# A change to a kernel

A Trainium2 kernel in raw Bass for eight cores. Each change is traced through the code before it is run; then its result is given, and at the end why.

## The inputs

From the reference program:

~~~python
D_MODEL = 1024
BATCH = 32
SEQ = 256
DEPTH = 2
DEC_BATCH = 4
DEC_SEQ = 2048
PAST_LEN = 256
GRID_W = 64
POOL_WIDTH = D_MODEL // 4
POOL_GROUPS = 4
POOL_GROUP_DIM = POOL_WIDTH // POOL_GROUPS
POOL_WINDOWS = (2, 4, 8, 16)
HY_WIDTH = D_MODEL // 4
HY_ORDER = 2
HY_DIRS = 2
HY_BANDS = 16
HY_EMB = 1 + 2 * HY_BANDS
HY_FFN = 64
HY_SHORT = 3
HY_TARGET = 1e-2
HY_FAST = 0.3
HY_SLOW = 1.5
NA_HEAD_DIM = 64
NA_WIDTH = D_MODEL // 2
NA_HEADS = NA_WIDTH // NA_HEAD_DIM
NA_MAX_KH = 8
NA_KW = 16
MIX_WIDTH = POOL_WIDTH + HY_WIDTH + NA_WIDTH
IN_WIDTH = POOL_WIDTH + (HY_ORDER + 1) * HY_WIDTH + 3 * NA_WIDTH
D_FF = 4 * D_MODEL
N_MOD = 6
NORM_EPS = 1e-6
Q_BLOCK = 128
def setup_inputs(seed: int = 0) -> dict:
    key = jax.random.key(seed)
    ks = jax.random.split(key, 32)
    f32 = jnp.float32
    D = D_MODEL
    def nrm(k, shape, scale):
        return scale * jax.random.normal(k, shape, f32)
    return {
        "x_prompt": nrm(ks[0], (BATCH, SEQ, D), 1.0),
        "x_sample": nrm(ks[1], (DEC_BATCH, DEC_SEQ, D), 1.0),
        "cache_k": nrm(ks[2], (DEC_BATCH, DEPTH, PAST_LEN, NA_HEADS, NA_HEAD_DIM), 1.0),
        "cache_v": nrm(ks[3], (DEC_BATCH, DEPTH, PAST_LEN, NA_HEADS, NA_HEAD_DIM), 1.0),
        "c": nrm(ks[4], (DEC_BATCH, D), 1.0),
        "c_ctx": nrm(ks[5], (D,), 1.0),
        "norm1_g": 1.0 + nrm(ks[6], (DEPTH, D), 0.02),
        "norm2_g": 1.0 + nrm(ks[7], (DEPTH, D), 0.02),
        "w_mod": nrm(ks[8], (DEPTH, D, N_MOD * D), 0.5 * D ** -0.5),
        "b_mod": nrm(ks[9], (DEPTH, N_MOD * D), 0.01),
        "w_in": nrm(ks[10], (DEPTH, D, IN_WIDTH), D ** -0.5),
        "pool_w": nrm(ks[11], (DEPTH, POOL_GROUPS, POOL_GROUP_DIM, POOL_GROUP_DIM), POOL_GROUP_DIM ** -0.5),
        "pool_scale": 1.0 + nrm(ks[12], (DEPTH, POOL_WIDTH), 0.1),
        "hy_conv_w": nrm(ks[13], (DEPTH, HY_SHORT, (HY_ORDER + 1) * HY_WIDTH), HY_SHORT ** -0.5),
        "hy_conv_b": nrm(ks[14], (DEPTH, (HY_ORDER + 1) * HY_WIDTH), 0.01),
        "hy_f1_w": nrm(ks[15], (DEPTH, HY_EMB, HY_FFN), 2.0 * HY_EMB ** -0.5),
        "hy_f1_b": nrm(ks[16], (DEPTH, HY_FFN), 0.1),
        "hy_f1_freq": 1.0 + nrm(ks[17], (DEPTH, HY_FFN), 0.1),
        "hy_f2_w": nrm(ks[18], (DEPTH, HY_FFN, HY_FFN), 2.0 * HY_FFN ** -0.5),
        "hy_f2_b": nrm(ks[19], (DEPTH, HY_FFN), 0.1),
        "hy_f2_freq": 1.0 + nrm(ks[20], (DEPTH, HY_FFN), 0.1),
        "hy_f3_w": nrm(ks[21], (DEPTH, HY_FFN, HY_DIRS * HY_ORDER * HY_WIDTH), HY_FFN ** -0.5),
        "hy_bias": nrm(ks[22], (DEPTH, HY_ORDER, HY_WIDTH), 0.1),
        "q_norm_g": 1.0 + nrm(ks[23], (DEPTH, NA_HEAD_DIM), 0.02),
        "k_norm_g": 1.0 + nrm(ks[24], (DEPTH, NA_HEAD_DIM), 0.02),
        "rel_bias": nrm(ks[25], (DEPTH, NA_HEADS, 2 * NA_MAX_KH - 1, 2 * NA_KW - 1), 0.1),
        "w_out": nrm(ks[26], (DEPTH, MIX_WIDTH, D), MIX_WIDTH ** -0.5),
        "w_up": nrm(ks[27], (DEPTH, D, D_FF), D ** -0.5),
        "w_down": nrm(ks[28], (DEPTH, D_FF, D), D_FF ** -0.5),
    }
~~~

## The kernel

This version passes the check below. Parts that the changes do not touch are left out, as marked.

~~~python
import numpy as np
import ml_dtypes
import concourse.bass as bass
import concourse.mybir as mybir
from concourse.bass_utils import run_bass_kernel_spmd
F32 = mybir.dt.float32
BF16 = mybir.dt.bfloat16
ALU = mybir.AluOpType
AF = mybir.ActivationFunctionType
AX = mybir.AxisListType
NPBF = ml_dtypes.bfloat16
D = 1024
NT = 2048
NTILE = 16
NCH = 8
# ... lines 16 to 19 left out
PI_C = 3.14159
MAGIC = 12582912.0
TWO_PI = 6.283185307179586
C_N1G, C_N2G, C_BMOD, C_PSC, C_CW, C_CB, C_HB = 0, 8, 16, 64, 66, 84, 90
PL = 94
C_COND = 2 * PL
C_FLAG = C_COND + 8
C_EPS = C_FLAG + 1
C_TAU0 = C_EPS + 1
C_SGN = C_TAU0 + 16
NV = C_SGN + 1
class Arena:
# ... lines 32 to 53 left out
    def s(self, name, shape, dt):
        t = self._alloc(name, shape, dt, self.cur)
        self.cur += self._bytes(shape, dt)
        assert self.cur <= self.TOP, f"SBUF overflow at {name}: {self.cur}"
        return t
    def reset(self, to=None):
        self.cur = self.persist if to is None else to
    def at(self, name, shape, dt, off):
        return self._alloc(name, shape, dt, off)
    def mark(self):
        return self.cur
# ... lines 65 to 80 left out
    def at(self, n):
        return self.base + n
def build_nc():
# ... lines 84 to 86 left out
    x_in = din("x_in", [NT, D])
# ... lines 88 to 104 left out
    wn_d = din("wn", [128, 16, 128], BF16)
# ... lines 106 to 118 left out
    pe, act, dve, pool, sp = nc.tensor, nc.scalar, nc.vector, nc.gpsimd, nc.sync
    A = Arena(nc)
    psS0 = nc.alloc_psum_tensor("psS0", [128, 1024], F32)
    psS1 = nc.alloc_psum_tensor("psS1", [128, 1024], F32)
    psO = nc.alloc_psum_tensor("psO", [128, 512], F32)
    psG = nc.alloc_psum_tensor("psG", [128, 1024], F32)
    psT = nc.alloc_psum_tensor("psT", [128, 1024], BF16)
    BANKS = [psG[:, 0:512], psG[:, 512:1024], psO[:, :], psS0[:, 0:512], psS0[:, 512:1024],
             psS1[:, 0:512], psS1[:, 512:1024]]
    smallt = A.p("small", [128, NV], F32)
    sfilt = A.p("sfilt", [128, 4], F32)
    silu_c = A.p("silu_c", [128, 8], BF16)
    identb = A.p("identb", [128, 128], BF16)
    identf = A.p("identf", [128, 128], F32)
# ... lines 133 to 135 left out
    nw = A.p("nw", [128, 2, 12], F32)
    PRE_X = A.mark()
    xT = A.p("xT", [128, NCH, NT], F32)
    HT_OFF = A.mark()
    hT = A.p("hT", [128, NCH, NT], BF16)
    WN = A.p("wnext", [128, 8, 768], BF16)
    def sm(col, n=1):
        return smallt[:, col:col + n]
    eps_ap = sm(C_EPS)
    sigs = {}
    def sig(name):
        if name not in sigs:
            sigs[name] = Sig(nc, name)
        return sigs[name]
    def closes(**counts):
        for name, n in counts.items():
            sigs[name].base += n
# ... lines 153 to 166 left out
    sp.dma_start(out=smallt[:, :], in_=small).then_inc(const_ld.h, 16)
    sp.dma_start(out=sfilt[:, :], in_=sfilt_d).then_inc(const_ld.h, 16)
    sp.dma_start(out=identb[:, :], in_=identb_d).then_inc(const_ld.h, 16)
    sp.dma_start(out=identf[:, :], in_=identf_d).then_inc(const_ld.h, 16)
    sp.dma_start(out=onesm[:, :], in_=onesm_d).then_inc(const_ld.h, 16)
# ... lines 172 to 175 left out
    def wsrc(src, r0, r1, c0, c1):
        return src[r0:r1, c0:c1].rearrange("(k p) c -> p k c", p=128)
    wn_ld = sig("wn_ld")
    def pool_prefetch(kind, l, hh=0, parts=(0, 1, 2)):
        if kind == "pool":
            pool.dma_start(out=WN[:, :, 0:256], in_=wsrc(w_in[l], 0, D, 0, 256)).then_inc(wn_ld.h, 16)
            return 1
        if kind == "attn":
            for part in parts:
                c0 = 1024 + part * 512 + hh * 256
                pool.dma_start(out=WN[:, :, part * 256:(part + 1) * 256],
                               in_=wsrc(w_in[l], 0, D, c0, c0 + 256)).then_inc(wn_ld.h, 16)
            return len(parts)
        pool.dma_start(out=WN[:, :, :], in_=wsrc(w_in[l], 0, D, 256, 1024)).then_inc(wn_ld.h, 16)
        return 1
    ada_mm = sig("ada_mm")
    pm = BANKS[6]
    def pe_ada(wmt, j0, ncols, silu_c):
        for jc in range(ncols):
            for k in range(8):
                m = pe.matmul(pm[:, j0 + jc:j0 + jc + 1], lhsT=wmt[:, k, jc * 128:(jc + 1) * 128],
                              rhs=silu_c[:, k:k + 1], start=(k == 0), stop=(k == 7))
        m.then_inc(ada_mm.h, 1)
    NADA = 6
# ... lines 200 to 236 stand in the diff
        wm_ld = [sig("wm_ld0"), sig("wm_ld1")]
# ... lines 238 to 254 stand in the diff
        def sp_prog():
            sp.dma_start(out=zT[:, :], in_=zT_d).then_inc(flt_ld.h, 16)
            for l in range(2):
                sp.dma_start(out=w1[:, l * 64:(l + 1) * 64], in_=f1_w[l]).then_inc(flt_ld.h, 16)
            sp.wait_ge(w2_zero.h, w2_zero.at(1))
# ... lines 260 to 265 stand in the diff
                sp.dma_start(out=ring[n % NR][:, :, :],
                             in_=fwd_d[n % 16].rearrange("p (s f) -> p s f", s=16)).then_inc(fw_ld[n % NR].h, 16)
            def store(n):
                l, j, ri = n // 16, n % 16 // 2, n % 2
                sp.wait_ge(kst_done.h, kst_done.at(2 * n + 2))
                for o in range(2):
# ... lines 272 to 294 stand in the diff
        def pool_prog():
            def slab(sl):
                if sl >= 2:
# ... lines 298 to 314 stand in the diff
                if n >= 2:
                    pool.wait_ge(kh_st[n % 2].h, kh_st[n % 2].at(32 * (n // 2)))
                pool.tensor_tensor(out=kst[n % 2][:, 0, :], in0=ke[:, :], in1=ko[:, :],
                                   op=ALU.add).then_inc(kst_done.h, 1)
                pool.tensor_tensor(out=kst[n % 2][:, 1, :], in0=ke[:, :], in1=ko[:, :],
                                   op=ALU.subtract).then_inc(kst_done.h, 1)
            return n_wn
        def pe_prog():
            def ada(sl):
                if sl == 0:
# ... lines 325 to 340 stand in the diff
                    pe.wait_ge(wnt_ld.h, wnt_ld.at(16))
                if g == 16:
                    pe.wait_ge(rnf_done.h, rnf_done.at(2))
                pe.wait_ge(abs_done.h, abs_done.at(g + 1))
                for cb in range(2):
# ... lines 346 to 351 stand in the diff
                for par in range(2):
                    ev, mm = ((ke_ev, ke_mm), (ko_ev, ko_mm))[par]
                    if n >= 1:
# ... lines 355 to 556 stand in the diff
        n_wn = pool_prog()
        pe_prog()
# ... lines 559 to 565 stand in the diff
                          op=ALU.add).then_inc(mod_sum.h, 1)
        mod_sum.base += 1
    def ada_scale(l, which):
        cg, cs = ((C_N1G, 8), (C_N2G, 32))[which]
        dve.wait_ge(mod_sum.h, mod_sum.base)
        dve.scalar_tensor_tensor(out=modA[:, l, which * 8:(which + 1) * 8], in0=modv[:, l, cs:cs + 8],
                                 scalar=1.0, in1=sm(l * PL + cg, 8), op0=ALU.add, op1=ALU.mult)
    mod_sum = sig("mod_sum")
    sqa_done, sqd_done, ssq_mm, ln_done, rstd_done, xs_done, hn_done = (
        sig("sqa_done"), sig("sqd_done"), sig("ssq_mm"), sig("ln_done"), sig("rstd_done"), sig("xs_done"),
        sig("hn_done"))
    def norm_scratch(where=None):
        o = A.mark() if where is None else where
        rstd = [A.at(f"rstd{i}", [128, 512], F32, o + 2048 * i) for i in range(2)]
        tmpn = [A.at(f"tmpn{i}", [128, 512], F32, o + 4096 + 2048 * i) for i in range(2)]
        if where is None:
            A.reset(o + 8192)
        return rstd, tmpn
    def act_squares(b, ks, ready=None):
        bs = slice(b * 512, (b + 1) * 512)
        for k in ks:
            if ready is not None:
                act.wait_ge(ready[0], ready[1] + k)
            i = act.activation(out=hT[:, k, bs], in_=xT[:, k, bs], func=AF.Square)
        i.then_inc(sqa_done.h, 1)
    def dve_squares(b, ks):
        bs = slice(b * 512, (b + 1) * 512)
        for k in ks:
            i = dve.tensor_tensor(out=hT[:, k, bs], in0=xT[:, k, bs], in1=xT[:, k, bs], op=ALU.mult)
        i.then_inc(sqd_done.h, 1)
    def pe_ssq(b, bank):
        for k in range(8):
            m = pe.matmul(bank, lhsT=onesm[:, :], rhs=hT[:, k, b * 512:(b + 1) * 512], start=(k == 0), stop=(k == 7))
        m.then_inc(ssq_mm.h, 1)
    def act_rstd(b, bank, rstd):
        act.wait_ge(ssq_mm.h, ssq_mm.at(b + 1))
        if b >= 2:
            act.wait_ge(xs_done.h, xs_done.at(8 * (b - 1)))
        act.activation(out=rstd[b % 2][:, :], in_=bank, func=AF.Ln, bias=eps_ap).then_inc(ln_done.h, 1)
        act.wait_ge(ln_done.h, ln_done.at(b + 1))
        act.activation(out=rstd[b % 2][:, :], in_=rstd[b % 2][:, :], func=AF.Exp, scale=-0.5).then_inc(rstd_done.h, 1)
    def dve_scale(l, which, b, rstd, tmpn):
        bs = slice(b * 512, (b + 1) * 512)
        dve.wait_ge(rstd_done.h, rstd_done.at(b + 1))
        for k in range(8):
            n = b * 8 + k
            if n >= 2:
                dve.wait_ge(hn_done.h, hn_done.at(n - 1))
            dve.scalar_tensor_tensor(out=tmpn[n % 2][:, :], in0=xT[:, k, bs],
                                     scalar=modA[:, l, which * 8 + k:which * 8 + k + 1], in1=rstd[b % 2][:, :],
                                     op0=ALU.mult, op1=ALU.mult).then_inc(xs_done.h, 1)
    def act_shift(l, which, b, k, tmpn):
        n = b * 8 + k
        c = 24 * which + k
        act.wait_ge(xs_done.h, xs_done.at(n + 1))
        act.activation(out=hT[:, k, b * 512:(b + 1) * 512], in_=tmpn[n % 2][:, :], func=AF.Identity,
                       bias=modv[:, l, c:c + 1]).then_inc(hn_done.h, 1)
    def norm_closes(n_sqd):
        closes(sqa_done=4, sqd_done=n_sqd, ssq_mm=4, ln_done=4, rstd_done=4, xs_done=32, hn_done=32)
# ... lines 625 to 640 left out
    def dve_wout(l, gate_col):
        for n in range(32):
            dc, b = n // 4, n % 4
            bs = slice(b * 512, (b + 1) * 512)
# ... lines 645 to 654 left out
    def sp_attn_tables(l, hh, tables):
        ebt, _, gkrow, gtmp = tables
        sp.dma_start(out=gkrow[:, :], in_=gqk[l, :, 512:768]).then_inc(sig("gk_ld").h, 16)
        sp.dma_start(out=gtmp[:, :], in_=gcol[l]).then_inc(sig("gt_ld").h, 16)
# ... lines 659 to 665 left out
    def pool_phase(l):
# ... lines 667 to 729 left out
        def act_prog():
# ... lines 731 to 738 left out
            for n in range(8):
                b, gp = n // 2, n % 2
                act.wait_ge(yp_mm.h, yp_mm.at(n + 1))
                act.activation(out=ypT[:, gp, b * 512:(b + 1) * 512], in_=BANKS[n % 4], func=AF.Identity,
                               scale=sm(lo + C_PSC + gp)).then_inc(yp_ev.h, 1)
# ... lines 744 to 758 left out
        closes(apool_ld=16, wblk_zero=1, wblk_ld=64, pup_mm=16, pup_ev0=8, pup_ev1=8, band_mm=16, band_ev0=8,
               band_ev1=8, yp_mm=8, yp_ev=8, wn_ld=16 * n_wn)
        stage_barrier()
        return ypT, tables
    def attn_phase(l, hh, ypT, tables):
# ... lines 764 to 790 left out
        def bc64(t, first, n, width):
            a_ = t[:, :]
# ... lines 793 to 817 left out
        def pool_qkv():
# ... lines 819 to 823 left out
            def half(q):
# ... lines 825 to 844 left out
        def pe_qkv():
# ... lines 846 to 868 left out
            def tr(i):
# ... lines 870 to 874 left out
                for c in range(2):
                    m = pe.transpose(out=QTB[:, c * 128:(c + 1) * 128], in_=qkb[i % 3][:, c * 128:(c + 1) * 128],
                                     identity=identb[:, :])
# ... lines 878 to 897 left out
        def act_qkv():
# ... lines 899 to 905 left out
            def kt(i):
# ... lines 907 to 909 left out
                act.activation(out=KT[:, :, i * 128:(i + 1) * 128],
                               in_=KTB.rearrange("p (c t) -> p c t", c=2), func=AF.Identity,
                               scale=gprod[:, 0:1]).then_inc(kt_done.h, 1)
# ... lines 913 to 984 left out
        closes(ebt_ld0=16, ebt_ld1=16, ebt_ld2=16, ebt_ld3=16, gk_ld=16, gt_ld=16, kc_ld=16, vc_ld=16, kc_tr=1,
               kct_done=2, qk_mm=16, v_mm=16, gprod_done=1, v_ev=16, va_done=16, ss_done=16, rs_done=16,
               sq_done=16, qkb_done=16, knr_done=16, kn_done=16, q_tr=16, k_tr=16, qt_done=16, kt_done=16,
               v_st0=96, v_st1=80, v_st2=80, k_st0=96, k_st1=80, k_st2=80, ln_ss=16, eb_exp=16, ada_mm=NHALF)
        for s_ in wm_ld:
# ... lines 990 to 1130 left out
        closes(kz_zero=6, kz_done=80, sc_mm=80, sc_exp=80, bm_done=64, pv_mm=64, rcp_done=16, yt_done=16)
# ... lines 1132 to 1168 left out
        closes(y_tr=8, y_ev0=4, y_ev1=4)
# ... lines 1170 to 1173 left out
    def hyena_phase(l, ynaT):
# ... lines 1175 to 1183 left out
        sp.dma_start(out=tab[:, 0, :, :], in_=tab_d[0].rearrange("p (a m) -> p a m", a=8)).then_inc(tab_ld.h, 16)
        sp.dma_start(out=tab[:, 1, :, :], in_=tab_d[1].rearrange("p (a m) -> p a m", a=8)).then_inc(tab_ld.h, 16)
        mark = A.mark()
# ... lines 1187 to 1234 left out
        closes(hu_mm=24, hu_ev=48, cv_step=18, cv_done=6)
# ... lines 1236 to 1255 left out
        EB = [BANKS[0], BANKS[1], BANKS[2], psT[:, :].bitcast(F32)]
        OB = [BANKS[3], BANKS[4], BANKS[5], BANKS[6]]
# ... lines 1258 to 1264 left out
        u_done = sig("u_done")
# ... lines 1266 to 1279 left out
            def filters(o, j):
                n = o * 8 + j
                if n >= NKB:
                    sp.wait_ge(uv_done.h, uv_done.at(n - NKB + 1))
                sp.dma_start(out=kb[n % NKB][:, :, :, :],
                             in_=khat[l, o, j].rearrange("p (s r c) -> p s r c", s=2, r=2)
                             ).then_inc(kb_ld[n % NKB].h, 16)
# ... lines 1287 to 1379 left out
        def dve_fft():
            def gate_sum(o, par, n):
                cc, tb = n // 2, n % 2
                G = o * 8 + par * 4 + n
# ... lines 1384 to 1387 left out
            for o in range(2):
# ... lines 1389 to 1425 left out
                for n in range(4):
                    G = o * 8 + n
# ... lines 1428 to 1466 left out
        closes(z_tr=16, z_ev0=8, z_ev1=8, f_mm=16, od_ev=16, xpm_done=16, u_done=16, uv_done=16, y_done=16, pm_done=32,
               ie_mm=16, io_mm=32, gst_done=16, ze_new=8, zo_new=8)
# ... lines 1469 to 1481 left out
        rstd, tmpn = norm_scratch()
# ... lines 1483 to 1488 left out
        QB = [BANKS[4], BANKS[5]]
# ... lines 1490 to 1519 left out
            def slab(q):
                if q >= 2:
                    pool.wait_ge(ada_mm.h, ada_mm.at(q - 1))
                pool.dma_start(out=wms[q % 2][:, :, :],
                               in_=wsrc(w_mod[l + 1], 0, D, q * 512, (q + 1) * 512)).then_inc(wms_ld[q % 2].h, 16)
# ... lines 1525 to 1557 left out
            def ada(q):
                if q == 6:
                    pe.wait_ge(mod_sum.h, mod_sum.at(1))
                pe.wait_ge(wms_ld[q % 2].h, wms_ld[q % 2].at(16 * (q // 2 + 1)))
                pe_ada(wms[q % 2], q * 4, 4, silu_c)
            def ssq(b, nth_norm):
                pe.wait_ge(sqa_done.h, sqa_done.at(nth_norm * 4 + b + 1))
                if b >= 2:
                    pe.wait_ge(ln_done.h, ln_done.at(nth_norm * 4 + b - 1))
                elif nth_norm:
                    pe.wait_ge(ln_done.h, ln_done.at(b + 3))
                pe_ssq(b, QB[b % 2])
# ... lines 1570 to 1624 left out
            def squares(b):
                act_squares(b, range(8), (x_upd.h, x_upd.at(8 * b + 1)))
# ... lines 1627 to 1705 left out
        closes(up_mm=128, relu_done=128, act_done=128, dn_mm=128, xm_upd=128, wn_ld=16 * n_wn, ada_mm=NSLAB,
               wo_mm=32, x_upd=32)
        for s_ in wms_ld:
# ... lines 1709 to 1784 left out
    decay = np.exp(-t * deltas[None, :]).astype(np.float32)
# ... lines 1786 to 1789 left out
    wn = (pos < L).astype(np.float32).reshape(16, 128).T
    wn = np.repeat(wn[:, :, None], 128, axis=2)
    tau0 = (pos % L != 0).astype(np.float32).reshape(16, 128).T
    return zT, np.ascontiguousarray(dec), np.ascontiguousarray(wn), np.ascontiguousarray(tau0)
def _pool_consts(L, nblk):
    T = L * nblk
    out = np.zeros((128, 4, 3, 4, 128), np.float32)
    tl = np.arange(L)
    for g, wd in enumerate((2, 4, 8, 16)):
# ... lines 1799 to 1843 left out
        zT, dec, wn, tau0 = _hyena_consts(L, nblk)
# ... lines 1845 to 1931 left out
~~~

## The check

Each version is built for the chip and then run in the instruction-level simulator with its race detector on. The run must end, and the outputs must be finite and agree with the reference within bounds. A version can fail by a data race, a semaphore race, a deadlock, NaN or inf, wrong values, a read of memory that it has not written, or a refusal by the build. The simulator fills memory that was never written with NaN and refuses most reads of bytes that still belong to an earlier tile.

## Change 1, to the kernel above

~~~diff
--- before.py
+++ after.py
@@ -200,37 +200,38 @@
     def prologue():
         X0 = PRE_X
         A.reset()
-        adt = [A.at("ad0", [128, 2, 16, 512], BF16, X0), A.s("ad1", [128, 2, 16, 512], BF16)]
+        adt = [A.at("ad0", [128, 2, 16, 512], BF16, HT_OFF), A.s("ad1", [128, 2, 16, 512], BF16)]
+        tmp = A.at("tmp", [128, NT], F32, HT_OFF)
+        h1 = A.at("h1", [128, NT], F32, HT_OFF + 8192)
+        NKD = 4
+        kdr = [A.at(f"kdr{i}", [128, 1024], BF16, X0 + 2048 * i) for i in range(NKD)]
+        absk = [A.at(f"absk{i}", [128, 1024], BF16, X0 + 8192 + 2048 * i) for i in range(2)]
+        wn = A.at("wn", [128, 16, 128], BF16, X0 + 12288)
+        rnf = A.at("rnf", [128, 1024], F32, X0 + 16384)
+        wab = [A.at(f"wab{i}", [128, 512], F32, X0 + 20480 + 2048 * i) for i in range(2)]
+        w3 = [A.at(f"w3{i}", [128, 1024], BF16, X0 + 24576 + 2048 * i) for i in range(2)]
+        h2m = A.at("h2m", [128, 1024], BF16, X0 + 28672)
         decay = A.at("decay", [128, 16, 256], F32, X0 + 32768)
         zT = A.at("zT", [33, NT], F32, X0 + 49152)
-        wn = A.at("wn", [128, 16, 128], BF16, X0 + 49152)
         pre = A.at("pre", [128, NT], F32, X0 + 57344)
-        absk = [A.at(f"absk{i}", [128, 1024], BF16, X0 + 57344 + 2048 * i) for i in range(2)]
-        u12 = [A.at(f"u12{i}", [128, 2, 512], BF16, X0 + 57344 + 4096 + 2048 * i) for i in range(2)]
-        tmp = A.at("tmp", [128, NT], F32, HT_OFF)
-        h1 = A.at("h1", [128, NT], F32, HT_OFF + 8192)
-        kd = A.at("kd", [128, 16, 1024], BF16, HT_OFF)
-        NR = 5
+        ws = [[A.at(f"ws{l}_{i}", [128, 512], BF16, X0 + 49152 + 5120 * l + 1024 * i) for i in range(5)]
+              for l in range(2)]
+        NR, NX = 5, 3
         ring = [A.s(f"fw{i}", [128, 16, 128], BF16) for i in range(NR)]
         rstd, tmpn = norm_scratch(A.mark())
         wm = [A.s(f"wm{i}", [128, 8, 512], BF16) for i in range(2)]
-        rnf_off = A.mark()
-        rnf = A.s("rnf", [128, 1024], F32)
-        rn = A.s("rn", [128, 4, 512], BF16)
+        xst = [A.s(f"xst{i}", [128, D], F32) for i in range(NX)]
         ke = A.s("ke", [128, 512], F32)
         ko = A.s("ko", [128, 512], F32)
         kst = [A.s(f"kst{i}", [128, 2, 512], F32) for i in range(2)]
-        h2_off = A.mark()
         h2 = A.s("h2", [128, NT], BF16)
-        xst = [A.at("xst0", [128, D], F32, rnf_off), A.at("xst1", [128, D], F32, h2_off)]
-        w3 = [A.s(f"w3{i}", [128, 1024], BF16) for i in range(2)]
         w1 = A.s("w1", [33, 128], F32)
         w2 = A.s("w2", [128, 128], F32)
         sigm = A.s("sigm", [128, 8], F32)
-        fb = A.s("fb", [128, 2], F32)
-        SB = [BANKS[0], BANKS[1]]
+        fb = A.s("fb", [128, 5], F32)
+        SB = [BANKS[0], BANKS[1], BANKS[2], BANKS[3]]
         EB, OB = BANKS[0], BANKS[1]
-        KB = [BANKS[4], BANKS[5]]
+        KB = [BANKS[3], BANKS[4], BANKS[5]]
         NB = [BANKS[2], psT[:, :].bitcast(F32)]
         XB = [BANKS[3], BANKS[4]]
         QB = [BANKS[2], BANKS[5]]
@@ -238,17 +239,23 @@
         flt_ld, w3_ld, wnt_ld, dec_ld = sig("flt_ld"), sig("w3_ld"), sig("wnt_ld"), sig("dec_ld")
         fw_ld = [sig(f"fw_ld{i}") for i in range(NR)]
         kh_st = [sig("kh_st0"), sig("kh_st1")]
-        x_ld = [sig(f"x_ld{i}") for i in range(2)]
+        x_ld = [sig(f"x_ld{i}") for i in range(NX)]
         sg_done, silu_done, w2_zero, w3_zero = sig("sg_done"), sig("silu_done"), sig("w2_zero"), sig("w3_zero")
         sine_mm, sine_pre, sine_dve, sine_red, h_done = (
             sig("sine_mm"), sig("sine_pre"), sig("sine_dve"), sig("sine_red"), sig("h_done"))
         fb_done, kd_mm, kd_ev, abs_done, kn_mm = (
             sig("fb_done"), sig("kd_mm"), sig("kd_ev"), sig("abs_done"), sig("kn_mm"))
-        rnf_done, rn_done, u_done, ad_done, ad_sub = (
+        rnf_done, rn_done, wab_done, wpm_done, wfb_done = (
             sig("rnf_done"), sig("rn_done"), sig("u_done"), sig("ad_done"), sig("ad_sub"))
+        hm_copy, hm_done = sig("hm_copy"), sig("hm_done")
         ke_mm, ko_mm, ke_ev, ko_ev, kst_done, mod_done = (
             sig("ke_mm"), sig("ko_mm"), sig("ke_ev"), sig("ko_ev"), sig("kst_done"), sig("mod_done"))
         x_tr, x_ev0, x_ev1 = sig("x_tr"), sig("x_ev0"), sig("x_ev1")
+        def first(l, t, half):
+            return 2 * (l * 16 + t) + half
+        def second(l, t, half):
+            return 64 + first(l, t, half)
+        X_AT = 4
         def tokens(tile):
             a_ = h2[:, 256 * (tile % 8) + tile // 8:256 * (tile % 8) + tile // 8 + 1]
             return bass.AP(tensor=a_.tensor, offset=a_.offset, ap=[[a_.ap[0][0], 128], [2, 128]])
@@ -260,6 +267,7 @@
             for l in range(2):
                 sp.dma_start(out=w2[l * 64:(l + 1) * 64, l * 64:(l + 1) * 64], in_=f2_w[l]).then_inc(flt_ld.h, 16)
             sp.dma_start(out=decay[:, :, :], in_=decay_d).then_inc(dec_ld.h, 16)
+            sp.dma_start(out=wn[:, :, :], in_=wn_d).then_inc(wnt_ld.h, 16)
             def table(n):
                 if n >= NR:
                     sp.wait_ge(ko_mm.h, ko_mm.at(n - NR + 1))
@@ -272,23 +280,18 @@
                     sp.dma_start(out=khat[l, o, j].rearrange("p (s r c) -> p s r c", s=2, r=2)[:, :, ri, :],
                                  in_=kst[n % 2][:, :, o * 256:(o + 1) * 256]).then_inc(kh_st[n % 2].h, 16)
             def x_tile(i):
-                if i == 0:
-                    sp.wait_ge(ad_done.h, ad_done.at(32))
-                if i >= 2:
-                    sp.wait_ge(x_tr.h, x_tr.at(2 * (i - 1)))
-                sp.dma_start(out=xst[i % 2][:, :], in_=x_in[i * 128:(i + 1) * 128, :]).then_inc(x_ld[i % 2].h, 16)
+                if i >= NX:
+                    sp.wait_ge(x_tr.h, x_tr.at(2 * (i - NX + 1)))
+                sp.dma_start(out=xst[i % NX][:, :], in_=x_in[i * 128:(i + 1) * 128, :]).then_inc(x_ld[i % NX].h, 16)
             for n in range(NR):
                 table(n)
-            sp.wait_ge(sine_mm.h, sine_mm.at(4))
-            sp.dma_start(out=wn[:, :, :], in_=wn_d).then_inc(wnt_ld.h, 16)
             for n in range(32):
                 if n + NR < 32:
                     table(n + NR)
                 if n >= 1:
                     store(n - 1)
-                if 15 <= n < 23:
-                    x_tile(2 * (n - 15))
-                    x_tile(2 * (n - 15) + 1)
+                if 0 <= n + 2 - X_AT < 16:
+                    x_tile(n + 2 - X_AT)
             store(31)
             for i in range(2):
                 sp.wait_ge(kh_st[i].h, kh_st[i].at(16 * 32))
@@ -298,17 +301,15 @@
                     pool.wait_ge(ada_mm.h, ada_mm.at(sl - 1))
                 pool.dma_start(out=wm[sl % 2][:, :, :],
                                in_=wsrc(w_mod[0], 0, D, sl * 512, (sl + 1) * 512)).then_inc(wm_ld[sl % 2].h, 16)
-            slab(0)
+            pool.wait_ge(w3_zero.h, w3_zero.at(2))
             for l in range(2):
                 pool.dma_start(out=w3[l][l * 64:(l + 1) * 64, :], in_=f3_w[l]).then_inc(w3_ld.h, 16)
+            pool.wait_ge(dec_ld.h, dec_ld.at(16))
+            slab(0)
             slab(1)
             n_wn = pool_prefetch("pool", 0) + pool_prefetch("attn", 0, 0, (1, 2))
             for sl in range(2, NADA):
                 slab(sl)
-            for t in range(16):
-                pool.wait_ge(u_done.h, u_done.at(t + 1))
-                pool.tensor_tensor(out=adt[0][:, 1, t, :], in0=u12[t % 2][:, 0, :], in1=u12[t % 2][:, 1, :],
-                                   op=ALU.subtract).then_inc(ad_sub.h, 1)
             for n in range(32):
                 pool.wait_ge(ke_ev.h, ke_ev.at(n + 1))
                 pool.wait_ge(ko_ev.h, ko_ev.at(n + 1))
@@ -325,16 +326,19 @@
                     pe.wait_ge(silu_done.h, silu_done.at(1))
                 pe.wait_ge(wm_ld[sl % 2].h, wm_ld[sl % 2].at(16 * (sl // 2 + 1)))
                 pe_ada(wm[sl % 2], sl * 4, 4, silu_c)
+            def bank_free(m):
+                if m >= 3:
+                    pe.wait_ge(kd_ev.h, kd_ev.at(m - 2))
+                return KB[m % 3]
             def taps(l, t):
-                g = l * 16 + t
-                if g == 0:
+                if l == 0 and t == 0:
                     pe.wait_ge(w3_ld.h, w3_ld.at(32))
-                    pe.wait_ge(w3_zero.h, w3_zero.at(2))
-                    pe.wait_ge(h_done.h, h_done.at(2))
+                if l == 0:
+                    pe.wait_ge(h_done.h, h_done.at(4 + t % 8 // 2 + 1))
                 for cb in range(2):
-                    if g >= 1:
-                        pe.wait_ge(kd_ev.h, kd_ev.at(2 * g - 1 + cb))
-                    pe.matmul(KB[cb], lhsT=tokens(t), rhs=w3[l][:, cb * 512:(cb + 1) * 512], start=True, stop=True).then_inc(kd_mm.h, 1)
+                    bank = bank_free(first(l, t, cb))
+                    pe.matmul(bank, lhsT=tokens(t), rhs=w3[l][:, cb * 512:(cb + 1) * 512], start=True,
+                              stop=True).then_inc(kd_mm.h, 1)
             def norm(l, t):
                 g = l * 16 + t
                 if g == 0:
@@ -346,6 +350,22 @@
                     m = pe.matmul(NB[cb], lhsT=wn[:, t, :], rhs=absk[g % 2][:, cb * 512:(cb + 1) * 512],
                                   start=(t == 0), stop=(t == 15))
                 m.then_inc(kn_mm.h, 1)
+            def normed_taps(l, t):
+                wf, wb, wbn, wp, wd = ws[l]
+                if t == 0:
+                    pe.wait_ge(hm_done.h, hm_done.at(2))
+                    pe.wait_ge(wfb_done.h, wfb_done.at(3 * l + 3))
+                if t == 8:
+                    pe.wait_ge(wpm_done.h, wpm_done.at(2 * l + 2))
+                for half in range(2):
+                    bank = bank_free(second(l, t, half))
+                    if t < 8:
+                        pe.matmul(bank, lhsT=tokens(t), rhs=wf[:, :], start=True, stop=False)
+                        m = pe.matmul(bank, lhsT=h2m[:, t * 128:(t + 1) * 128], rhs=(wb, wbn)[half][:, :],
+                                      start=False, stop=True)
+                    else:
+                        m = pe.matmul(bank, lhsT=tokens(t), rhs=(wp, wd)[half][:, :], start=True, stop=True)
+                    m.then_inc(kd_mm.h, 1)
             def filters(n):
                 l, jt = n // 16, n % 16
                 pe.wait_ge(fw_ld[n % NR].h, fw_ld[n % NR].at(16 * (n // NR + 1)))
@@ -355,202 +375,232 @@
                         pe.wait_ge(ev.h, ev.at(n))
                     for s_ in range(8):
                         if jt == 0:
-                            pe.wait_ge(ad_done.h, ad_done.at(l * 16 + par * 8 + s_ + 1))
-                        elif n == 1:
-                            pe.wait_ge(ad_sub.h, ad_sub.at(par * 8 + s_ + 1))
+                            pe.wait_ge(kd_ev.h, kd_ev.at(second(l, par * 8 + s_, 1) + 1))
                         m = pe.matmul((EB, OB)[par], lhsT=ring[n % NR][:, par * 8 + s_, :],
                                       rhs=adt[l][:, jt % 2, par * 8 + s_, :], start=(s_ == 0), stop=(s_ == 7))
                     m.then_inc(mm.h, 1)
             def x_tile(i):
-                pe.wait_ge(x_ld[i % 2].h, x_ld[i % 2].at(16 * (i // 2 + 1)))
+                pe.wait_ge(x_ld[i % NX].h, x_ld[i % NX].at(16 * (i // NX + 1)))
                 for hb in range(2):
                     if i >= 1:
                         pe.wait_ge((x_ev0, x_ev1)[hb].h, (x_ev0, x_ev1)[hb].at(i))
+                    else:
+                        pe.wait_ge(kd_ev.h, kd_ev.at(128))
                     for kk in range(4):
                         k = hb * 4 + kk
                         m = pe.transpose(out=XB[hb][:, kk * 128:(kk + 1) * 128],
-                                         in_=xst[i % 2][:, k * 128:(k + 1) * 128], identity=identf[:, :])
+                                         in_=xst[i % NX][:, k * 128:(k + 1) * 128], identity=identf[:, :])
                     m.then_inc(x_tr.h, 1)
+            def ssq(b):
+                pe.wait_ge(sqd_done.h, sqd_done.at(2 * b + 2))
+                if b >= 2:
+                    pe.wait_ge(ln_done.h, ln_done.at(b - 1))
+                pe_ssq(b, QB[b % 2])
             pe.wait_ge(flt_ld.h, flt_ld.at(80))
             for li, (wmat, kdim, src) in enumerate(((w1, 33, zT), (w2, 128, h1))):
                 for b in range(4):
                     n = li * 4 + b
-                    if n >= 2:
-                        pe.wait_ge(sine_pre.h, sine_pre.at(n - 1))
-                    if li == 1 and b == 0:
-                        pe.wait_ge(h_done.h, h_done.at(1))
-                    pe.matmul(SB[b % 2], lhsT=wmat[0:kdim, :], rhs=src[0:kdim, b * 512:(b + 1) * 512], start=True,
+                    if li == 1:
+                        pe.wait_ge(sine_pre.h, sine_pre.at(b + 1))
+                        pe.wait_ge(h_done.h, h_done.at(b + 1))
+                    pe.matmul(SB[b], lhsT=wmat[0:kdim, :], rhs=src[0:kdim, b * 512:(b + 1) * 512], start=True,
                               stop=True).then_inc(sine_mm.h, 1)
-                if li == 0:
-                    ada(0)
+            pe.wait_ge(sine_pre.h, sine_pre.at(8))
             taps(0, 0)
+            for g in range(32):
+                if g + 1 < 32:
+                    taps((g + 1) // 16, (g + 1) % 16)
+                if g >= 1:
+                    norm((g - 1) // 16, (g - 1) % 16)
+                if g in (11, 27):
+                    ada(g // 16)
+            norm(1, 15)
             for t in range(16):
-                if t + 1 < 16:
-                    taps(0, t + 1)
-                if t >= 1:
-                    norm(0, t - 1)
-                if t % 4 == 1:
-                    ada(1 + t // 4)
-            norm(0, 15)
-            ada(5)
-            for n in range(16):
+                normed_taps(0, t)
+            ada(2)
+            for n in range(32):
                 filters(n)
-                if n < 8:
-                    for t in (2 * n, 2 * n + 1):
-                        taps(1, t)
-                        if t >= 2:
-                            norm(1, t - 2)
-                elif n == 8:
-                    norm(1, 14)
-                    norm(1, 15)
-            for n in range(16, 32):
-                filters(n)
-                if n < 24:
-                    x_tile(2 * (n - 16))
-                    x_tile(2 * (n - 16) + 1)
-                if n >= 20 and n % 2 == 1 and n <= 27:
-                    b = (n - 21) // 2
-                    pe.wait_ge(sqa_done.h, sqa_done.at(b + 1))
-                    pe.wait_ge(sqd_done.h, sqd_done.at(b + 1))
-                    if b >= 2:
-                        pe.wait_ge(ln_done.h, ln_done.at(b - 1))
-                    pe_ssq(b, QB[b % 2])
+                if n < 4:
+                    for t in range(4 * n, 4 * n + 4):
+                        normed_taps(1, t)
+                if n in (1, 4, 8):
+                    ada(3 + (1, 4, 8).index(n))
+                if 0 <= n - X_AT < 16:
+                    x_tile(n - X_AT)
+                if n in (18, 19, 21, 22):
+                    ssq((18, 19, 21, 22).index(n))
         def act_prog():
             act.activation(out=sigm[:, :], in_=sm(C_COND, 8), func=AF.Sigmoid).then_inc(sg_done.h, 1)
-            for li, dst in enumerate((h1, h2)):
-                act.wait_ge(sine_red.h, sine_red.at(li + 1))
-                act.activation(out=dst[:, :], in_=tmp[:, :], func=AF.Sin).then_inc(h_done.h, 1)
+            act.wait_ge(fb_done.h, fb_done.at(4))
+            def sine(n):
+                li, b = n // 4, n % 4
+                bs = slice(b * 512, (b + 1) * 512)
+                act.wait_ge(sine_red.h, sine_red.at(n + 1))
+                act.activation(out=(h1, h2)[li][:, bs], in_=tmp[:, bs], func=AF.Sin,
+                               scale=-2.0 * PI_C).then_inc(h_done.h, 1)
+            for n in range(8):
+                li, b = n // 4, n % 4
+                act.wait_ge(sine_mm.h, sine_mm.at(n + 1))
+                if li == 1:
+                    act.wait_ge(sine_red.h, sine_red.at(b + 1))
+                act.activation(out=pre[:, b * 512:(b + 1) * 512], in_=SB[b], func=AF.Identity,
+                               scale=fb[:, 2 * li:2 * li + 1], bias=fb[:, 2 * li + 1:2 * li + 2]
+                               ).then_inc(sine_pre.h, 1)
+                if n >= 1:
+                    sine(n - 1)
+            sine(7)
             def absolute(g):
                 act.wait_ge(kd_ev.h, kd_ev.at(2 * g + 2))
                 if g >= 2:
                     act.wait_ge(kn_mm.h, kn_mm.at(g - 1))
-                act.activation(out=absk[g % 2][:, :], in_=kd[:, g % 16, :], func=AF.Abs).then_inc(abs_done.h, 1)
-            def scale(l):
-                act.wait_ge(rnf_done.h, rnf_done.at(3 * l + 3))
-                act.copy(out=rn[:, 0, :], in_=rnf[:, 0:512]).then_inc(rn_done.h, 1)
-                for v in range(2):
-                    act.activation(out=rn[:, 1 + v, :], in_=rnf[:, 512:1024], func=AF.Identity,
-                                   scale=sm(C_TAU0 + v)).then_inc(rn_done.h, 1)
-                act.copy(out=rn[:, 3, :], in_=rnf[:, 512:1024]).then_inc(rn_done.h, 1)
-            def filters(n):
+                act.activation(out=absk[g % 2][:, :], in_=kdr[g % NKD][:, :], func=AF.Abs).then_inc(abs_done.h, 1)
+            def over(l):
+                act.wait_ge(kn_mm.h, kn_mm.at(16 * (l + 1)))
+                if l == 1:
+                    act.wait_ge(wab_done.h, wab_done.at(2))
+                for cb in range(2):
+                    act.activation(out=rnf[:, cb * 512:(cb + 1) * 512], in_=NB[cb], func=AF.Ln,
+                                   bias=eps_ap).then_inc(rnf_done.h, 1)
+                act.wait_ge(rnf_done.h, rnf_done.at(2 * l + 2))
+                act.activation(out=rnf[:, :], in_=rnf[:, :], func=AF.Exp, scale=-1.0).then_inc(rn_done.h, 1)
+            def weights(l):
+                act.wait_ge(wab_done.h, wab_done.at(2 * l + 2))
+                for i in range(3):
+                    act.activation(out=ws[l][i][:, :], in_=wab[min(i, 1)][:, :], func=AF.Identity,
+                                   scale=(1.0, 1.0, -1.0)[i]).then_inc(wfb_done.h, 1)
+            def even_tokens():
+                a_ = h2[:, 0:1]
+                act.wait_ge(h_done.h, h_done.at(8))
+                act.copy(out=h2m[:, :], in_=bass.AP(tensor=a_.tensor, offset=a_.offset,
+                                                    ap=[[a_.ap[0][0], 128], [2, 1024]])).then_inc(hm_copy.h, 1)
+            for g in range(32):
+                absolute(g)
+                if g == 15:
+                    over(0)
+                if g == 25:
+                    weights(0)
+                if g == 28:
+                    even_tokens()
+            over(1)
+            weights(1)
+            for n in range(32):
                 if n >= 1:
                     act.wait_ge(kst_done.h, kst_done.at(2 * n))
                 act.wait_ge(ke_mm.h, ke_mm.at(n + 1))
                 act.copy(out=ke[:, :], in_=EB).then_inc(ke_ev.h, 1)
                 act.wait_ge(ko_mm.h, ko_mm.at(n + 1))
                 act.copy(out=ko[:, :], in_=OB).then_inc(ko_ev.h, 1)
-            for t in range(16):
-                absolute(t)
-            scale(0)
-            for n in range(16):
-                filters(n)
-                if n < 8:
-                    for t in (2 * n, 2 * n + 1):
-                        absolute(16 + t)
-                elif n == 8:
-                    scale(1)
-            for n in range(16, 32):
-                filters(n)
-                if n in (18, 20, 22, 24):
-                    b = (n - 18) // 2
-                    act.wait_ge(x_ev0.h, x_ev0.at(4 * b + 4))
-                    act.wait_ge(x_ev1.h, x_ev1.at(4 * b + 4))
-                    act_squares(b, range(0, 8, 2))
-                if n in (22, 24, 26, 28):
-                    b = (n - 22) // 2
+                if n in (19, 20, 23, 25):
+                    b = (19, 20, 23, 25).index(n)
                     act_rstd(b, QB[b % 2], rstd)
-                if n in (24, 26, 28, 30):
-                    for k in range(8):
-                        act_shift(0, 0, (n - 24) // 2, k, tmpn)
+                if 21 <= n < 29:
+                    for k in range(4):
+                        act_shift(0, 0, (n - 21) // 2, (n - 21) % 2 * 4 + k, tmpn)
         def dve_prog():
             dve.memset(w2[:, :], 0.0).then_inc(w2_zero.h, 1)
             for l in range(2):
                 dve.memset(w3[l][(1 - l) * 64:(2 - l) * 64, :], 0.0).then_inc(w3_zero.h, 1)
+            for li in range(2):
+                dve.tensor_scalar(out=fb[:, 2 * li:2 * li + 1], in0=sfilt[:, 2 * li + 1:2 * li + 2],
+                                  scalar1=1.0 / TWO_PI, scalar2=None, op0=ALU.mult).then_inc(fb_done.h, 1)
+            dve.wait_ge(fb_done.h, fb_done.at(2))
+            for li in range(2):
+                dve.tensor_tensor(out=fb[:, 2 * li + 1:2 * li + 2], in0=sfilt[:, 2 * li:2 * li + 1],
+                                  in1=fb[:, 2 * li:2 * li + 1], op=ALU.mult).then_inc(fb_done.h, 1)
+            dve.tensor_scalar(out=fb[:, 4:5], in0=sm(C_FLAG), scalar1=-1.0, scalar2=1.0, op0=ALU.mult,
+                              op1=ALU.add).then_inc(fb_done.h, 1)
             dve.wait_ge(sg_done.h, sg_done.at(1))
             dve.tensor_tensor(out=silu_c[:, :], in0=sigm[:, :], in1=sm(C_COND, 8),
                               op=ALU.mult).then_inc(silu_done.h, 1)
-            for li in range(2):
-                dve.tensor_tensor(out=fb[:, li:li + 1], in0=sfilt[:, 2 * li:2 * li + 1],
-                                  in1=sfilt[:, 2 * li + 1:2 * li + 2], op=ALU.mult).then_inc(fb_done.h, 1)
-            dve.wait_ge(fb_done.h, fb_done.at(2))
-            for li in range(2):
-                for b in range(4):
-                    dve.wait_ge(sine_mm.h, sine_mm.at(li * 4 + b + 1))
-                    dve.tensor_scalar(out=pre[:, b * 512:(b + 1) * 512], in0=SB[b % 2],
-                                      scalar1=sfilt[:, 2 * li + 1:2 * li + 2], scalar2=fb[:, li:li + 1],
-                                      op0=ALU.mult, op1=ALU.add).then_inc(sine_pre.h, 1)
-                dve.wait_ge(sine_pre.h, sine_pre.at(4 * li + 4))
-                if li == 1:
-                    dve.wait_ge(h_done.h, h_done.at(1))
-                dve.tensor_scalar(out=tmp[:, :], in0=pre[:, :], scalar1=1.0 / TWO_PI, scalar2=MAGIC,
-                                  op0=ALU.mult, op1=ALU.add).then_inc(sine_dve.h, 1)
-                dve.wait_ge(sine_dve.h, sine_dve.at(3 * li + 1))
-                dve.tensor_scalar(out=tmp[:, :], in0=tmp[:, :], scalar1=MAGIC, scalar2=-TWO_PI,
-                                  op0=ALU.subtract, op1=ALU.mult).then_inc(sine_dve.h, 1)
-                dve.wait_ge(sine_dve.h, sine_dve.at(3 * li + 2))
-                dve.tensor_tensor(out=tmp[:, :], in0=tmp[:, :], in1=pre[:, :],
-                                  op=ALU.add).then_inc(sine_dve.h, 1)
-                dve.wait_ge(sine_dve.h, sine_dve.at(3 * li + 3))
-                dve.tensor_scalar(out=tmp[:, :], in0=tmp[:, :], scalar1=PI_C, scalar2=-PI_C, op0=ALU.min,
-                                  op1=ALU.max).then_inc(sine_red.h, 1)
-            dve.wait_ge(h_done.h, h_done.at(2))
+            for n in range(8):
+                bs = slice(n % 4 * 512, (n % 4 + 1) * 512)
+                dve.wait_ge(sine_pre.h, sine_pre.at(n + 1))
+                if n >= 4:
+                    dve.wait_ge(h_done.h, h_done.at(n - 3))
+                dve.tensor_scalar(out=tmp[:, bs], in0=pre[:, bs], scalar1=MAGIC, scalar2=None,
+                                  op0=ALU.add).then_inc(sine_dve.h, 1)
+                dve.wait_ge(sine_dve.h, sine_dve.at(n + 1))
+                dve.scalar_tensor_tensor(out=tmp[:, bs], in0=tmp[:, bs], scalar=MAGIC, in1=pre[:, bs],
+                                         op0=ALU.subtract, op1=ALU.subtract).then_inc(sine_red.h, 1)
+            def decayed(out, m, t):
+                dcy = decay[:, t, :]
+                dve.wait_ge(kd_mm.h, kd_mm.at(m + 1))
+                dve.tensor_tensor(out=out.rearrange("p (h c) -> p h c", h=2),
+                                  in0=KB[m % 3].rearrange("p (h c) -> p h c", h=2),
+                                  in1=bass.AP(tensor=dcy.tensor, offset=dcy.offset,
+                                              ap=[[dcy.ap[0][0], 128], [0, 2], [1, 256]]),
+                                  op=ALU.mult).then_inc(kd_ev.h, 1)
+            def weights(l):
+                dve.wait_ge(rn_done.h, rn_done.at(l + 1))
+                if l == 1:
+                    dve.wait_ge(wfb_done.h, wfb_done.at(3))
+                    dve.wait_ge(wpm_done.h, wpm_done.at(2))
+                for i in range(2):
+                    dve.tensor_tensor(out=wab[i][:, :], in0=w3[l][:, i * 512:(i + 1) * 512],
+                                      in1=rnf[:, i * 512:(i + 1) * 512], op=ALU.mult).then_inc(wab_done.h, 1)
+                dve.wait_ge(wab_done.h, wab_done.at(2 * l + 2))
+                for i, op in enumerate((ALU.add, ALU.subtract)):
+                    dve.tensor_tensor(out=ws[l][3 + i][:, :], in0=wab[0][:, :], in1=wab[1][:, :],
+                                      op=op).then_inc(wpm_done.h, 1)
+            def masked_tokens():
+                dve.wait_ge(fb_done.h, fb_done.at(5))
+                dve.wait_ge(hm_copy.h, hm_copy.at(1))
+                dve.memset(h2m[:, 0:1], 0.0).then_inc(hm_done.h, 1)
+                a_ = h2m[:, 128:129]
+                others = bass.AP(tensor=a_.tensor, offset=a_.offset, ap=[[a_.ap[0][0], 128], [128, 7], [1, 1]])
+                dve.tensor_scalar(out=others, in0=others, scalar1=fb[:, 4:5], scalar2=None,
+                                  op0=ALU.mult).then_inc(hm_done.h, 1)
             dve.wait_ge(dec_ld.h, dec_ld.at(16))
+            for g in range(32):
+                if g >= NKD:
+                    dve.wait_ge(abs_done.h, abs_done.at(g - NKD + 1))
+                for cb in range(2):
+                    decayed(kdr[g % NKD][:, cb * 512:(cb + 1) * 512], 2 * g + cb, g % 16)
+                if g == 23:
+                    weights(0)
+            masked_tokens()
             for l in range(2):
                 for t in range(16):
-                    g = l * 16 + t
-                    for cb in range(2):
-                        dve.wait_ge(kd_mm.h, kd_mm.at(2 * g + cb + 1))
-                        dcy = decay[:, t, :]
-                        dcy_b = bass.AP(tensor=dcy.tensor, offset=dcy.offset,
-                                        ap=[[dcy.ap[0][0], 128], [0, 2], [1, 256]])
-                        dve.tensor_tensor(
-                            out=kd[:, t, cb * 512:(cb + 1) * 512].rearrange("p (h c) -> p h c", h=2),
-                            in0=KB[cb].rearrange("p (h c) -> p h c", h=2), in1=dcy_b,
-                            op=ALU.mult).then_inc(kd_ev.h, 1)
-                dve.wait_ge(kn_mm.h, kn_mm.at(16 * (l + 1)))
-                if l == 1:
-                    dve.wait_ge(rn_done.h, rn_done.at(4))
-                for cb in range(2):
-                    dve.tensor_scalar(out=rnf[:, cb * 512:(cb + 1) * 512], in0=NB[cb], scalar1=1e-6,
-                                      scalar2=None, op0=ALU.add).then_inc(rnf_done.h, 1)
-                dve.wait_ge(rnf_done.h, rnf_done.at(3 * l + 2))
-                dve.reciprocal(out=rnf[:, :], in_=rnf[:, :]).then_inc(rnf_done.h, 1)
-                for t in range(16):
-                    v = 1 if t == 0 else (2 if t < 8 else 3)
-                    u = u12[t % 2]
-                    if t in (0, 1, 8):
-                        dve.wait_ge(rn_done.h, rn_done.at(4 * l + v + 1))
-                    if l == 0 and t >= 2:
-                        dve.wait_ge(ad_sub.h, ad_sub.at(t - 1))
-                    dve.tensor_tensor(out=u[:, :, :], in0=kd[:, t, :].rearrange("p (h c) -> p h c", h=2),
-                                      in1=rn[:, 0:v + 1:v, :], op=ALU.mult).then_inc(u_done.h, 1)
-                    dve.wait_ge(u_done.h, u_done.at(l * 16 + t + 1))
-                    m = dve.tensor_tensor(out=adt[l][:, 0, t, :], in0=u[:, 0, :], in1=u[:, 1, :], op=ALU.add)
-                    if l == 1:
-                        m = dve.tensor_tensor(out=adt[l][:, 1, t, :], in0=u[:, 0, :], in1=u[:, 1, :],
-                                              op=ALU.subtract)
-                    m.then_inc(ad_done.h, 1)
+                    for half in range(2):
+                        decayed(adt[l][:, half, t, :], second(l, t, half), t)
+                    if l == 0 and t == 10:
+                        weights(1)
+            for l in range(2):
+                for which, tap in enumerate((0, 2)):
+                    dve.tensor_scalar(out=nw[:, l, which * 6:(which + 1) * 6],
+                                      in0=sm(l * PL + C_CW + tap * 6, 6), scalar1=sm(C_FLAG), scalar2=-1.0,
+                                      op0=ALU.mult, op1=ALU.mult)
+            def x_tile(i):
+                for hb in range(2):
+                    dve.wait_ge(x_tr.h, x_tr.at(2 * i + hb + 1))
+                    dve.tensor_copy(out=xT[:, 4 * hb:4 * hb + 4, i * 128:(i + 1) * 128],
+                                    in_=XB[hb].rearrange("p (k t) -> p k t", k=4)
+                                    ).then_inc((x_ev0, x_ev1)[hb].h, 1)
+            def squares(b, half):
+                dve_squares(b, range(4 * half, 4 * half + 4))
+            for i in range(8):
+                x_tile(i)
             dve.wait_ge(ada_mm.h, ada_mm.at(NADA))
             dve.tensor_tensor(out=modv[:, 0, 0:24], in0=pm[:, 0:24], in1=sm(C_BMOD, 24),
                               op=ALU.add).then_inc(mod_done.h, 1)
             dve.wait_ge(mod_done.h, mod_done.at(1))
             dve.scalar_tensor_tensor(out=modA[:, 0, 0:8], in0=modv[:, 0, 8:16], scalar=1.0,
                                      in1=sm(C_N1G, 8), op0=ALU.add, op1=ALU.mult)
-            for l in range(2):
-                for which, tap in enumerate((0, 2)):
-                    dve.tensor_scalar(out=nw[:, l, which * 6:(which + 1) * 6],
-                                      in0=sm(l * PL + C_CW + tap * 6, 6), scalar1=sm(C_FLAG), scalar2=-1.0,
-                                      op0=ALU.mult, op1=ALU.mult)
+            for i in range(8, 13):
+                x_tile(i)
             dve.wait_ge(ko_mm.h, ko_mm.at(16))
-            for b in range(4):
-                for i in range(4 * b, 4 * b + 4):
-                    for hb in range(2):
-                        dve.wait_ge(x_tr.h, x_tr.at(2 * i + hb + 1))
-                        dve.tensor_copy(out=xT[:, 4 * hb:4 * hb + 4, i * 128:(i + 1) * 128],
-                                        in_=XB[hb].rearrange("p (k t) -> p k t", k=4)
-                                        ).then_inc((x_ev0, x_ev1)[hb].h, 1)
-                dve.wait_ge(x_ev1.h, x_ev1.at(4 * b + 4))
-                dve_squares(b, range(1, 8, 2))
+            dve.wait_ge(x_ev1.h, x_ev1.at(13))
+            squares(0, 0)
+            x_tile(13)
+            squares(0, 1)
+            squares(1, 0)
+            x_tile(14)
+            squares(1, 1)
+            x_tile(15)
+            dve.wait_ge(x_ev1.h, x_ev1.at(16))
+            for b in (2, 3):
+                squares(b, 0)
+                squares(b, 1)
             for b in range(4):
                 dve_scale(0, 0, b, rstd, tmpn)
         sp_prog()
@@ -559,7 +609,7 @@
         act_prog()
         dve_prog()
         closes(wm_ld0=16 * NADA // 2, wm_ld1=16 * NADA // 2, x_tr=32, x_ev0=16, x_ev1=16, flt_ld=80, w3_ld=32, wnt_ld=16, dec_ld=16, ada_mm=NADA, wn_ld=16 * n_wn)
-        norm_closes(4)
+        closes(sqd_done=8, ssq_mm=4, ln_done=4, rstd_done=4, xs_done=32, hn_done=32)
         stage_barrier()
     def ada_rest(l, j0, j1):
         dve.tensor_tensor(out=modv[:, l, j0:j1], in0=pm[:, j0:j1], in1=sm(l * PL + C_BMOD + j0, j1 - j0),
~~~

### Trace

1. Hunks in order.
- Buffers: `adt[0]` moves to HT_OFF. `kd`, `rn`, `u12` go. `kdr`, `absk`, `wn`, `rnf`, `wab`, `w3`, `h2m`, `ws` sit inside the xT range. `xst` becomes three own buffers. `SB` takes 4 banks, `KB` takes 3.
- Signals: `wab_done`, `wpm_done`, `wfb_done` take the old names "u_done", "ad_done", "ad_sub"; `hm_copy`, `hm_done`, `x_ld2` are new.
- SP: `wn` is loaded early; x tiles start at n=2.
- Pool: the `w3` DMAs wait for `w3_zero`; the subtract loop goes.
- PE: taps run for both layers, then a second `normed_taps` pass; x tiles from n=4; ssq at 18, 19, 21, 22.
- ACT: affine, sine, norm inverse, weights, masked-token copy.
- DVE: sine reduction in turns, `decayed`, `weights`, `masked_tokens`, all squares.
- Closes: `sqd_done=8`, no `sqa_done`.

2. Layout from X0, in bytes: kdr 0–8192, absk –12288, wn –16384, rnf –20480, wab –24576, w3 –28672, h2m –30720, decay 32768–49152, zT –57344, pre –65536. `ws[0]` is 49152–54272 and `ws[1]` 54272–59392. So `ws` overlaps zT and the first 2048 bytes of pre, both last read in the sine stage. The weights come after `h_done` 8 and `rn_done`, so the overlap is ordered.

3. Arena: 12288 bytes leave (rnf, rn, w3), 12288 arrive (three xst), and `fb` grows by 12. Locals: 32768+20480+16384+12288+4096+8192+4096+1024+32+20 = 99380, with the norm scratch aliasing `wm`. Persistent: 110592 plus about 2.5 KiB, taking the unseen lines as onesm, modv and modA. The sum is about 212.5 thousand against about 212,800, or about 208 KiB. `TOP` is not printed, but the growth is 12 bytes before padding.

4. Sine pipeline. Does it cycle? PE block 4 needs `sine_pre` 1 and `h_done` 1; ACT runs `sine(0)` at n=1. PE block 7 needs `h_done` 4; ACT runs `sine(3)` at n=4, ahead of n=7's wait for `sine_mm` 8. DVE at n=4 waits `h_done` 1. No cycle. Before pre is rewritten, ACT waits `sine_red.at(b + 1)`. Values: pre is in turns, tmp = round(pre) − pre, and the scale is −2·3.14159, so the argument stays inside ±π and gives sin(2π·pre). Bias is b·freq/2π. Four `fb_done` increments precede ACT's use.

5. First pass. Bank m%3 is reused after `kd_ev.at(m - 2)`, the evacuation of m−3. KB[0] is also SB[3]; `pe.wait_ge(sine_pre.h, sine_pre.at(8))` closes that. kdr slot g%4 is rewritten after `abs_done` g−3. At g=16 PE issues taps 17, needing `kd_ev` 32 and 33, then norm 15, needing `abs_done` 16; all are available while ACT sits in `over(0)`. `rnf_done` now counts 2 per layer, and the retained `rnf_done.at(2)` before norm 16 means both NB banks were read.

6. Weights. DVE `weights(0)` after g=23 needs `rn_done` 1, given by ACT after g=15. `over(1)` rewrites rnf after `wab_done` 2. `weights(1)` rewrites wab after `wfb_done` 3 and its own `wpm_done` 2, and needs `rn_done` 2, which needs `kn_mm` 32 only. PE finishes norm 31 before the second pass, so there is no cycle. PE's `wfb_done.at(6)` and `wpm_done.at(4)` cover layer 1.

7. Values of the second pass. `h2m` column 128t+p is token 256t+2p, as in `tokens(t)` for t<8. Column 0 is zeroed; columns 128…896 are scaled by 1−flag. The old code scaled backward taps by `C_TAU0` at t=0 and `C_TAU0 + 1` at t=1..7, zero at row 0 where pos % L is 0. That agrees if the flag is 1 for short sequences, as its use against conv leakage in `nw` suggests; the flag's fill is left out. `wf`+`wb` and `wf`−`wb` give the old sum and difference. Normalising w3 instead of the taps is the same algebra, since `wn` is repeated over 128 columns and every rnf row is equal. `eps_ap` matches 1e-6 if it holds NORM_EPS.

8. PSUM flags: each normed bank gets `start=True`, then `start=False` straight after, and no other group enters that bank between them. DVE reads one PSUM operand. Legal.

9. `adt[0]` lies over tmp and h1. DVE writes it after `kd_mm` 65; PE had already waited `h_done` 8 and issued the h1 matmuls earlier, and per the Trainium skill's TensorE page matmuls complete in program order. Ordered.

10. Filters with Pool. Pool's slab 5 waits `ada_mm` 4, from `ada(3)` at n=1. `filters(1)` needs ACT's n=0 copies, which wait for no `kst_done`. ACT n=1 waits Pool's n=0, after slab 5. PE reaches `ada(3)` first, so it runs on. `ada(4)` and `ada(5)` fall at n=4 and 8; DVE's wait for 6 precedes only x tile 8, PE n=12.

11. x tiles overwrite every part of the X0 range. Is anything there alive? PE tile 0 waits `kd_ev` 128, so all decays and normed taps are done, and with them ws, h2m and the ACT reads of wab. XB banks are free by the same line. SP reuses xst after `x_tr.at(2 * (i - NX + 1))`; tile 3 needs 2. Tile i is loaded at SP n=i+2, ahead of PE n=i+4.

12. Tail. `ko_mm` 16 frees `adt[0]` before squares write hT. ssq(0) at n=18 needs `sqd_done` 2, behind x tile 13 (PE n=17). ssq(1) needs 4, behind tile 14 (n=18). ssq(2) at 21 needs `ln_done` 1 from ACT n=19; ssq(3) needs 2 from n=20. `act_rstd(2)` at 23 needs `xs_done` 8, reachable after the shifts at 21–22; `act_rstd(3)` at 25 needs 16, after 23–24. Shifts end at n=28 with b=3, k=7. All consistent, as are the closes.

13. "u_done" is also a signal of `hyena_phase`, and the printed prologue closes never count it. Before it left 32, now 4, with base 0 either way on printed lines. Could that hang? A surplus cannot block a wait; it can only let one pass early. In the old version 32 exceeded every layer-0 target and led layer 1's too, so those waits already held nothing there. Only an unseen correction of 32 would turn this into a hang, and no printed line has one.

14. Weighing: no printed fault. The riskiest new access is the xT evacuation over live scratch, closed by `pe.wait_ge(kd_ev.h, kd_ev.at(128))`. The residual doubts are the reused signal name and the flag. The forecast is a pass.

Verdict before the run: it passes the check (chance of passing: 77 in 100).

### Result

The version passed the check. It also gave the right result on a Trainium2 chip.

## Why change 1 passed

A near version deadlocked:

~~~text
DeadlockException: Deadlock detected!
simulate(): machine quiescent with 5 timeline(s) still parked — deadlock:
  Core 0: DVE waits for ACT, ACT waits for DVE.
  Core 0: DVE is stuck at I-2840 (EventSemaphore, just before kernel.py:664): hn_done (Sem111) is 12 and must be >= 13. ACT I-2281 (Activation, kernel.py:671) would add 1, but comes 5 instructions after I-2276, where ACT is stuck; 115 more instructions would add to it.
[cut]
~~~

From that version to this one:

~~~diff
--- before.py
+++ after.py
@@ -491,6 +491,6 @@
                 act.wait_ge(ko_mm.h, ko_mm.at(n + 1))
                 act.copy(out=ko[:, :], in_=OB).then_inc(ko_ev.h, 1)
-                if n in (19, 20, 23, 24):
-                    b = (19, 20, 23, 24).index(n)
+                if n in (19, 20, 23, 25):
+                    b = (19, 20, 23, 25).index(n)
                     act_rstd(b, QB[b % 2], rstd)
                 if 21 <= n < 29:
@@ -610,5 +610,5 @@
         dve_prog()
         closes(wm_ld0=16 * NADA // 2, wm_ld1=16 * NADA // 2, x_tr=32, x_ev0=16, x_ev1=16, flt_ld=80, w3_ld=32, wnt_ld=16, dec_ld=16, ada_mm=NADA, wn_ld=16 * n_wn)
-        norm_closes(8)
+        closes(sqd_done=8, ssq_mm=4, ln_done=4, rstd_done=4, xs_done=32, hn_done=32)
         stage_barrier()
     def ada_rest(l, j0, j1):
~~~

The place most easily broken is the interlock between `act_rstd` and `act_shift`. `act_rstd(3)` waits `xs_done.at(8 * (b - 1))`, which is 16. `dve_scale` may issue its item n only after `hn_done.at(n - 1)`, because `tmpn` has two slots.

In this version `(19, 20, 23, 25)` puts `act_rstd(3)` after the shifts of n=21 to 24, so `hn_done` can reach 16. DVE's items 14 and 15 need only 13 and 14, and `xs_done` reaches 16.

The near version put it at 24, ahead of that trip's own shifts. ACT had issued 12 shifts and waited for 16. DVE had done 14 items, and its next waited for 13. The message shows that: `hn_done` "is 12 and must be >= 13". The add is I-2281, 5 instructions after I-2276: Ln, wait, Exp, wait, shift, counted from the `xs_done` wait. The message does not print ACT's own wait, but it says that ACT waits for DVE, and in `act_rstd(3)` only the `xs_done` wait before Ln is on DVE's counts; the `ssq_mm` wait is on PE's and would stand 6 instructions before the shift.

The other hunk matters too. `norm_closes(8)` would raise `sqa_done`'s base by 4 although nothing in this prologue increments it, so later `sqa_done` targets would stand 4 too high. Not run, since the first deadlock comes earlier. The deciding rule, that no wait may need counts produced only behind it, comes from the code.

The trace in hindsight. Step 12 decided it: "`act_rstd(3)` at 25 needs 16, after 23–24" is the margin the near version lacked.

Three false steps, all harmless. Step 6 says `rn_done` 2 "needs `kn_mm` 32 only"; `over(1)` also waits `wab_done` 2 and `rnf_done` 4. Step 10 says the wait for 6 "precedes only x tile 8"; it precedes x tiles 8 to 15, the `modv` and `modA` work and all squares. Step 8 says that each normed bank gets `start=True` and then `start=False`; only t < 8 does, and from t = 8 on a bank gets one matmul with `start=True, stop=True`.

Steps 3, 7 and 13 rested on left-out lines or assumed values. The pass settles the doubts on the flag and on a hang from the "u_done" surplus, for this check's inputs. It does not show that the surplus of 4 leaves every later "u_done" wait effective.

To carry over. When a step of one engine is moved within an interleaved loop, count what that engine has already issued at the new place against what its partner's slot-reuse wait needs. When increments of a signal are removed, check that its base is no longer advanced.
